# A change to a kernel

A Trainium2 kernel in raw Bass. Each change is traced through the code before it is run; then its result is given, and at the end why.

## The inputs

From the reference program:

~~~python
D_MODEL = 1024
BATCH = 1
SEQ = 128
DEPTH = 2
DEC_BATCH = 1
DEC_SEQ = 256
PAST_LEN = 128
GRID_W = 64
A_WIDTH = D_MODEL // 4
B_WIDTH = D_MODEL // 4
C_WIDTH = D_MODEL // 2
MIX_WIDTH = A_WIDTH + B_WIDTH + C_WIDTH
N_HEADS_ATTN = 8
HEAD_DIM = C_WIDTH // N_HEADS_ATTN
POOL_WINDOWS = (2, 4, 8, 16)
N_POOL_GROUPS = 4
POOL_GROUP_C = B_WIDTH // N_POOL_GROUPS
NA_ROWS_MAX = 8
NA_COLS = 16
NA_QB = NA_COLS
NA_KB = 2 * NA_COLS
PEER_HEADS = 8
PEER_KEYS = 128
PEER_EXPERTS = PEER_KEYS * PEER_KEYS
PEER_TOPK = 16
PEER_QDIM = 256
PEER_HALF = PEER_QDIM // 2
PEER_CHUNK = 128
IN_COLS = 3 * A_WIDTH + B_WIDTH + 3 * C_WIDTH
IN_SPLITS = [A_WIDTH, 2 * A_WIDTH, 3 * A_WIDTH, 3 * A_WIDTH + B_WIDTH,
             3 * A_WIDTH + B_WIDTH + C_WIDTH, 3 * A_WIDTH + B_WIDTH + 2 * C_WIDTH]
N_MOD = 6
EPS = 1e-6
NEG_INF = -1e30
kernel_name = 'hybrid_conv_pool_natten_peer_diffusion_step'
_drawn_inputs = setup_inputs
def setup_inputs(seed: int = 0) -> dict:
    key = jax.random.key(seed)
    ks = jax.random.split(key, 21)
    nrm = jax.random.normal
    f32 = jnp.float32
    D = D_MODEL
    return {
        'x_prompt': nrm(ks[0], (BATCH, SEQ, D), f32),
        'x_sample': nrm(ks[1], (DEC_BATCH, DEC_SEQ, D), f32),
        'c': nrm(ks[2], (DEC_BATCH, D), f32),
        'cache_k': nrm(ks[3], (DEC_BATCH, DEPTH, N_HEADS_ATTN, PAST_LEN, HEAD_DIM), f32),
        'cache_v': nrm(ks[4], (DEC_BATCH, DEPTH, N_HEADS_ATTN, PAST_LEN, HEAD_DIM), f32),
        'c_ctx': nrm(ks[5], (D,), f32),
        'norm1_g': 1.0 + 0.1 * nrm(ks[6], (DEPTH, D), f32),
        'norm2_g': 1.0 + 0.1 * nrm(ks[7], (DEPTH, D), f32),
        'w_ada': nrm(ks[8], (DEPTH, D, N_MOD * D), f32) * (0.5 * D ** -0.5),
        'b_ada': 0.02 * nrm(ks[9], (DEPTH, N_MOD * D), f32),
        'w_in': nrm(ks[10], (DEPTH, D, IN_COLS), f32) * D ** -0.5,
        'conv_w': nrm(ks[11], (DEPTH, 3, A_WIDTH), f32) * 3 ** -0.5,
        'pool_w': nrm(ks[12], (DEPTH, N_POOL_GROUPS, POOL_GROUP_C, POOL_GROUP_C), f32) * POOL_GROUP_C ** -0.5,
        'pool_scale': 1.0 + 0.1 * nrm(ks[13], (DEPTH, B_WIDTH), f32),
        'rpb': 0.1 * nrm(ks[14], (DEPTH, N_HEADS_ATTN, 2 * NA_ROWS_MAX - 1, 2 * NA_COLS - 1), f32),
        'w_out': nrm(ks[15], (DEPTH, MIX_WIDTH, D), f32) * MIX_WIDTH ** -0.5,
        'peer_wq': nrm(ks[16], (DEPTH, D, PEER_HEADS * PEER_QDIM), f32) * D ** -0.5,
        'peer_subkeys': nrm(ks[17], (DEPTH, PEER_HEADS, 2, PEER_KEYS, PEER_HALF), f32) * PEER_HALF ** -0.5,
        'peer_u': nrm(ks[18], (DEPTH, PEER_EXPERTS, D), f32) * D ** -0.5,
        'peer_v': nrm(ks[19], (DEPTH, PEER_EXPERTS, D), f32) * 0.5,
        'final_g': 1.0 + 0.1 * nrm(ks[20], (D,), f32),
    }
def setup_inputs(seed=0):
    import zlib
    import numpy as np
    out = dict(_drawn_inputs(seed))
    spreads = {}
    factors = {'rpb': 7.575}
    for name, (base, spread) in spreads.items():
        noise = np.random.default_rng([zlib.crc32(name.encode()), seed]).standard_normal(out[name].shape)
        drawn = base * np.exp(spread * noise) if base else spread * noise
        out[name] = __import__('jax').numpy.asarray(drawn.astype(out[name].dtype))
    for name, factor in factors.items():
        out[name] = (out[name] * factor).astype(out[name].dtype)
    return out
~~~

## The kernel

This version passes the check below. Parts that the changes do not touch are left out, as marked.

~~~python
from contextlib import ExitStack
import numpy as np
import concourse.bass as bass
from concourse import mybir
F32 = mybir.dt.float32
F32R = mybir.dt.float32r
U32 = mybir.dt.uint32
BF16 = mybir.dt.bfloat16
ALU = mybir.AluOpType
ACT = mybir.ActivationFunctionType
AX = mybir.AxisListType
P = 128
D = 1024
KC = D // P
DEPTH = 2
TCTX, TLAT = 128, 256
T = TCTX + TLAT
TB = T // P
SEGS = ((0, TCTX), (TCTX, T))
EPS = 1e-6
WCOLS = 256
AW = D // 4
CW = D // 2
NH, HD = 8, 64
SCALE = HD ** -0.5
GRID = 64
ROWS = TLAT // GRID
NCOLS = 16
DR, DC = 15, 31
TPW = 2 * GRID - 1
KEYS = TLAT + 128
PAD = 8
PW = T + 4 * PAD
SEG_AT = (PAD, TCTX + 3 * PAD)
PH, TOPK, NK = 8, 16, 128
HP = 2 * PH
NB = NK
G = 4
NG = NB // G
NEG = -3.0e38
ROW_ADA, ROW_G1, ROW_G2, ROW_PS, ROW_CONV, ROW_FG, NROWS = 0, 48, 56, 64, 66, 72, 80
SH1, SC1, GT1, SH2, SC2, GT2 = (KC * i for i in range(6))
C_ID, C_ONE, C_IOTA, C_FLIP, C_MASK, C_RCNT = 0, 128, 256, 384, 512, 576
NCONST = C_RCNT + 2 * T
# ... lines 45 to 50 left out
W_PER = W_SK0 + 2
WR = 4
U_PER = NB // 2
V_PER = 2 * NG
SP_OUT0, SP_WQ0 = 2 * N_IN, 2 * (N_IN + N_OUT)
N_SPLIT = SP_WQ0 + 2 * N_WQ
assert W_PER % WR == 0 and U_PER % WR == 0 and V_PER % WR == 0
FILLS = (W_PER + U_PER + V_PER) // WR
ADA_TURN = 18
OUT_AHEAD = 21
TOPK_STEPS, GATE_STEPS = 16, 16
EXP_STEP = 11
PIECES = 8
ALONE = NB - 8
ROUTE_STEPS = 15
BASE = 16512
class Signal:
    def __init__(self, nc, ctx, name, per, credit=0):
        self.sem = ctx.enter_context(nc.semaphore(name))
        self.per, self.credit = per, credit
    def at(self, l, k):
        return l * self.per + (self.credit + k)
class Chain:
    def __init__(self, eng, sig, base, per):
        self.eng, self.sem, self.base, self.per, self.n = eng, sig.sem, base, per, 0
    def then(self, ins, passed=None):
        self.n += 1
        ins.then_inc(self.sem, 1)
        self.eng.wait_ge(self.sem, self.base + self.n)
        if passed is not None:
            self.eng.sem_inc(passed.sem, 1)
    def close(self):
        assert self.n == self.per, (self.n, self.per)
def build(nc, x_prompt, x_sample, c, cache_k, cache_v, c_ctx, norm1_g, norm2_g, w_ada, b_ada, w_in, conv_w,
# ... lines 85 to 87 left out
    place = [BASE]
    def at(name, shape, dtype=F32, offset=None):
        size = (2 if dtype == BF16 else 4) * int(np.prod(shape[1:]))
        if offset is None:
            offset = place[0]
            place[0] += -(-size // 32) * 32
        assert offset + size <= nc.sbuf_usable_end, (name, offset + size)
        return nc.alloc_sbuf_tensor_at(name, list(shape), dtype, offset=offset)
# ... lines 96 to 100 left out
    vecs = at("vecs", [P, NROWS])
    silu_c = at("silu_c", [P, KC, 32])
    mods = at("mods", [P, 6 * KC, 2])
    gs = at("gs", [P, 2, KC, 2])
# ... lines 105 to 128 left out
    norm_t = at("norm_t", [P, 3, T])
# ... lines 130 to 168 left out
    ps = ctx.enter_context(nc.psum_tensor([P, 8, 512], F32))
    tab_dram = nc.dram_tensor("bias_scratch", (NH * DR, TPW), F32)
    gate_dram = nc.dram_tensor("gate_scratch", (NK, P, T), F32).ap()
    act_dram = nc.dram_tensor("act_scratch", (NB, P, T), F32).ap()
# ... lines 173 to 179 left out
    def S(name, per, credit=0):
        return Signal(nc, ctx, name, per, credit)
# ... lines 182 to 189 left out
    vec_tr = S("vec_tr", 1, credit=1)
    vec_rdy = S("vec_rdy", 1)
    w_ld = [S(f"w_ld{i}", 16 * FILLS) for i in range(WR)]
    mix_ld = S("mix_ld", 16)
    iota_rdy = S("iota_rdy", 0)
    w_used = S("w_used", W_PER)
    sq_rdy = S("sq_rdy", 2 * KC)
    sum_mm = S("sum_mm", 2)
    var_rdy = S("var_rdy", 2)
    std_rdy = S("std_rdy", 2)
    xn_rdy = S("xn_rdy", 2 * 4)
    h_rdy = S("h_rdy", 2 * 4)
    norm_ch = S("norm_ch", 2 * 5)
    ada_evac = S("ada_evac", 2)
    ada_tr = S("ada_tr", 2)
    mods_rdy = S("mods_rdy", 2)
    mods_ch = S("mods_ch", 2)
    sh_rdy = S("sh_rdy", 3 * 4)
    sl_rdy = S("sl_rdy", 3 * 4)
    ch_rdy = S("ch_rdy", N_SPLIT)
    cl_rdy = S("cl_rdy", N_SPLIT)
    pj_mm = S("pj_mm", 22)
    pj_evac = S("pj_evac", 22, credit=2)
    kc_mm = S("kc_mm", 1)
    kc_evac = S("kc_evac", 1)
# ... lines 215 to 229 left out
    NU = 3 * NH
# ... lines 231 to 255 left out
    NQ = T // 4
# ... lines 257 to 262 left out
    ut_mm = S("ut_mm", 2 * NB)
# ... lines 264 to 273 left out
    NV = 2 * NB
# ... lines 275 to 288 left out
    block = ctx.enter_context(nc.Block())
    def seg_cols(v):
        return slice(SEGS[v][0], SEGS[v][1])
    def ada_tile(slot):
        return wring[:, slot].rearrange("p k n -> p (k n)").rearrange("p (k n) -> p k n", k=KC // 2)
    def split_tile(M):
        if M < SP_OUT0:
            return W_IN0 + M // 2
        if M < SP_WQ0:
            return W_OUT0 + (M - SP_OUT0) // 2
        return W_WQ0 + (M - SP_WQ0) // 2
    def split_source(M):
        return wring[:, split_tile(M) % WR, :, (M % 2) * P:(M % 2 + 1) * P]
    def unit(n):
        head, b = divmod(n, 3)
        return head, b, (3 if b else 1), slice(b * P, (b + 1) * P)
    def s_bank(n):
        return (0, 1, 6)[n % 3]
    def output_units(eng, unit_step):
        with eng.Fori(0, NG // 2 - 1) as i:
            for n in range(4 * G):
                unit_step(i, n, False)
        for n in range(4 * G):
            unit_step(NG // 2 - 1, n, True)
    @block.sync
    def _(sp):
# ... lines 315 to 320 left out
        with sp.Fori(0, DEPTH) as l:
# ... lines 322 to 326 left out
            sp.dma_start(vec_nat[ROW_CONV:ROW_CONV + 6], conv_w[l].rearrange("w (k p) -> (w k) p", p=P)) \
              .then_inc(vec_ld.sem, 16)
            sp.dma_start(vec_nat[ROW_FG:ROW_FG + 8], final_g.rearrange("(k p) -> k p", p=P)) \
              .then_inc(vec_ld.sem, 16)
            for n in range(W_PER):
                for first, count, ada in ((0, N_ADA1, 0), (W_ADA2, N_ADA2, N_ADA1)):
                    if first <= n < first + count:
                        cols, half = divmod(n - first + ada, 2)
                        tile = w_ada[l, half * (D // 2):(half + 1) * (D // 2)].rearrange(
                            "(k p) n -> p k n", p=P)[:, :, cols * 512:(cols + 1) * 512]
                        dst = ada_tile(n % WR)
                for first, count, src in ((W_IN0, N_IN, w_in), (W_OUT0, N_OUT, w_out), (W_WQ0, N_WQ, peer_wq)):
                    if first <= n < first + count:
                        tile = src[l].rearrange("(k p) n -> p k n", p=P)[:, :, (n - first) * WCOLS:
                                                                         (n - first + 1) * WCOLS]
                        dst = wring[:, n % WR]
                if n >= W_SK0:
                    tile = peer_subkeys[l].rearrange("h q k d -> k (h q) d")[:, (n - W_SK0) * 8:
                                                                             (n - W_SK0 + 1) * 8]
                    dst = wring[:, n % WR].rearrange("p k n -> p (k n)")[:, 0:8 * P] \
                        .rearrange("p (s d) -> p s d", s=8)
                if n < WR:
                    sp.wait_ge(vlo_rdy.sem, vlo_rdy.at(l, G * (n + 1 - WR)))
                else:
                    sp.wait_ge(w_used.sem, w_used.at(l, n + 1 - WR))
                sp.dma_start(dst, tile).then_inc(w_ld[n % WR].sem, 16)
            def load_u(n, slot):
                sp.dma_start(wring[:, slot].rearrange("p k n -> p (k n)").rearrange("p (b d) -> p b d", b=2),
                             peer_u[l, bass.ds(n * (2 * P), 2 * P)].rearrange("(b p) d -> p b d", b=2)) \
                  .then_inc(w_ld[slot].sem, 16)
            def store_gates(tb, piece):
                keys = slice(piece * (NK // PIECES), (piece + 1) * (NK // PIECES))
                sp.dma_start(gate_dram[keys, :, bass.ds(tb * P, P)].rearrange("a b t -> b a t"), g_all[:, keys]) \
                  .then_inc(g_st.sem, 16)
            for n in range(WR):
                sp.wait_ge(w_used.sem, w_used.at(l, W_PER + n + 1 - WR))
                load_u(n, n)
            def more_u(i, gates_of=None, piece=0):
                for s in range(WR):
                    sp.wait_ge(ut_mm.sem, ut_mm.at(l, 0) + (i * (4 * WR) + 4 * (s + 1 - WR)))
                    load_u(i * WR + s, s)
                    if gates_of is not None:
                        store_gates(gates_of, piece + s)
            more_u(1)
            more_u(2)
            with sp.Fori(0, TB) as tb:
                more_u(tb * 4 + 3)
                more_u(tb * 4 + 4)
                sp.wait_ge(gq_evac.sem, gq_evac.at(l, 0) + (tb + 1) * (NQ // TB))
                more_u(tb * 4 + 5, tb, 0)
                more_u(tb * 4 + 6, tb, WR)
            more_u(4 * TB + 3)
            def load_ga(g, buf):
                for dst, src in ((gate2, gate_dram), (act2, act_dram)):
                    sp.dma_start(dst[:, buf], src[bass.ds(g * G, G)].rearrange("b e t -> e b t")) \
                      .then_inc(ga_ld[buf].sem, 16)
            def load_v(g, half, slot):
                sp.dma_start(wring[:, slot].rearrange("p k n -> p (k n)").rearrange("p (b d) -> p b d", b=G),
                             peer_v[l, bass.ds(g * (G * P), G * P), half * 512:(half + 1) * 512]
                             .rearrange("(b p) d -> p b d", b=G)).then_inc(w_ld[slot].sem, 16)
# ... lines 387 to 390 left out
            load_ga(1, 1)
            for n in range(WR):
                sp.wait_ge(ut_mm.sem, ut_mm.at(l, 2 * NB + 4 * (n + 1 - WR)))
                load_v(n // 2, n % 2, n)
            sp.wait_ge(act_st.sem, act_st.at(l, 16 * NB))
            sp.sem_inc(sp_passed.sem, 1)
            def group_loads(g, n, ga=True):
                if ga:
                    sp.wait_ge(w32_rdy.sem, l * NB + (g - 1) * G)
                    load_ga(g, n)
                for half in range(2):
                    slot = 2 * n + half
                    sp.wait_ge(vlo_rdy.sem, l * NV + (g * (2 * G) + (G * (half - 3) + vlo_rdy.credit)))
                    load_v(g, half, slot)
# ... lines 405 to 412 left out
    def _(pool):
        pool.sem_inc(act_free.sem, act_free.credit)
        nc.gpsimd.memset(silu_c[:], 0.0).then_inc(zero_rdy.sem, 1)
        with pool.Fori(0, DEPTH) as l:
# ... lines 417 to 450 left out
            nc.gpsimd.tensor_tensor(bias_v, bias_v, colmask.unsqueeze(1).to_broadcast([P, 2 * NH * ROWS, GRID]),
                                    ALU.add).then_inc(bias_rdy.sem, 1)
            pool.wait_ge(pj_evac.sem, pj_evac.at(l, 22))
            pool.sem_inc(pool_passed.sem, 1)
# ... lines 455 to 462 left out
            def store_acts(first, last):
                with pool.Fori(first // 2, last // 2) as i:
                    for b in range(2):
                        pool.wait_ge(gelu_rdy.sem, l * NB + (i * 2 + (b + 1 + gelu_rdy.credit)))
                        pool.sem_inc(pool_passed.sem, 1)
                        pool.dma_start(act_dram[i * 2 + b], act_h[:, b]).then_inc(act_st.sem, 16)
                        pool.wait_ge(act_st.sem, (l * NB + (i * 2 + (b + 1))) * 16)
                        pool.sem_inc(act_free.sem, 1)
# ... lines 471 to 476 left out
    def _(pe):
        for sig in (vec_tr, gq_mm, h_mm, v_mm):
            pe.sem_inc(sig.sem, sig.credit)
        def sums(N, blocks):
            for k in blocks:
                pe.wait_ge(sq_rdy.sem, N * KC + (k + 1))
                last = nc.tensor.matmul(ps[:, 5, 0:T], ones, h[:, k], start=(k == 0), stop=(k == KC - 1))
                if k == KC - 1:
                    last.then_inc(sum_mm.sem, 1)
# ... lines 486 to 494 left out
        with pe.Fori(0, DEPTH) as l:
# ... lines 496 to 500 left out
            def tile_in(n):
                pe.wait_ge(w_ld[n % WR].sem, w_ld[n % WR].at(l, 16 * (n // WR + 1)))
                return wring[:, n % WR]
            def modulation(n, t, banks):
                tile_in(n)
                w = ada_tile(n % WR)
                cols, half = divmod(t, 2)
                out = slice((cols % 4) * P, (cols % 4 + 1) * P)
                for k in range(KC // 2):
                    for j in range(4):
                        last = nc.tensor.matmul(ps[32 * j:32 * j + 32, banks[cols // 4], out],
                                                silu_c[:, half * (KC // 2) + k], w[:, k, j * P:(j + 1) * P],
                                                start=(half == 0 and k == 0),
                                                stop=(half == 1 and k == KC // 2 - 1))
                last.then_inc(w_used.sem, 1)
            def modulation_turned(part_, banks):
                pe.wait_ge(ada_evac.sem, ada_evac.at(l, part_ + 1))
                for i, bank in enumerate(banks):
                    for k in range(4):
                        at_ = (4 * i + k) * P
                        last = nc.tensor.transpose(ps[:, bank, k * P:(k + 1) * P], mod_raw[:, at_:at_ + P], ident)
                last.then_inc(ada_tr.sem, 1)
            for n in range(N_ADA1):
                modulation(n, n, (6,))
            modulation_turned(0, (6,))
            def columns_split(M):
                pe.wait_ge(cl_rdy.sem, cl_rdy.at(l, M + 1))
                if M % 2:
                    pe.sem_inc(w_used.sem, 1)
            def column_blocks(first, count, mm, evac, moving, after=None):
                for m in range(count):
                    columns_split(first + m)
                    pe.wait_ge(evac.sem, evac.at(l, m - 1))
                    for k in range(KC):
                        if m == 0 and k % 2 == 0:
                            pe.wait_ge(sl_rdy.sem, sl_rdy.at(l, 4 * moving + k // 2 + 1))
                        for n, (w, hx) in enumerate(((u_hi, h_lo), (u_hi, h_hi), (u_lo, h_hi))):
                            last = nc.tensor.matmul(ps[:, m % 2, 0:T], w[:, m % 2, k], hx[:, k],
                                                    start=(k == 0 and n == 0), stop=(k == KC - 1 and n == 2))
                    last.then_inc(mm.sem, 1)
                    if after is not None:
                        after(m)
            column_blocks(0, 16, pj_mm, pj_evac, 0)
            for n in range(2):
                columns_split(16 + 2 * n)
                columns_split(17 + 2 * n)
                for tb in range(TB):
                    m = 16 + n * TB + tb
                    cols = slice(tb * P, (tb + 1) * P)
                    out = ps[:, m % 2, 0:WCOLS].rearrange("p (b n) -> p b n", b=2)
                    pe.wait_ge(pj_evac.sem, pj_evac.at(l, m - 1))
                    for k in range(KC):
                        for i, (hx, w) in enumerate(((h_lo, u_hi), (h_hi, u_hi), (h_hi, u_lo))):
                            last = nc.tensor.matmul(out, hx[:, k, cols], w[:, :, k],
                                                    start=(k == 0 and i == 0), stop=(k == KC - 1 and i == 2))
                    last.then_inc(pj_mm.sem, 1)
            pe.wait_ge(pj_evac.sem, pj_evac.at(l, 16))
            pe.wait_ge(std_rdy.sem, std_rdy.at(l, 1))
            for k in range(4):
                last = nc.tensor.transpose(ps[:, 5, k * P:(k + 1) * P], kT[:, k, 0:P], ident)
            last.then_inc(kc_mm.sem, 1)
            pe.wait_ge(cache_ld.sem, cache_ld.at(l, 32))
            pe.wait_ge(mods_rdy.sem, mods_rdy.at(l, 1))
            for k in range(4):
                last = nc.tensor.transpose(ps[:, 6, k * P:(k + 1) * P], cK[:, k * P:(k + 1) * P], ident)
            last.then_inc(ck_mm.sem, 1)
            pe.wait_ge(poolw_ld.sem, poolw_ld.at(l, 64))
            pe.wait_ge(vec_rdy.sem, vec_rdy.at(l, 1))
            pe.wait_ge(pd_rdy.sem, pd_rdy.at(l, 1))
            for b, bank in enumerate((4, 7)):
# ... lines 571 to 576 left out
            def scores(n):
# ... lines 578 to 582 left out
                if b == 0:
                    nc.tensor.matmul(ps[:, bank, 0:P], q, kT[rows, head // 2, 0:TCTX], start=True, stop=True) \
                        .then_inc(s_mm.sem, 1)
                else:
                    nc.tensor.matmul(ps[:, bank, 0:TLAT], flip, bias[:, b - 1, head], start=True, stop=False)
                    nc.tensor.matmul(ps[:, bank, 0:TLAT], q, kT[rows, head // 2, TCTX:T], start=False, stop=True)
# ... lines 589 to 593 left out
            for n in range(NU + 1):
                if n + 2 < NU:
                    scores(n + 2)
                if n < N_ADA2:
                    modulation(W_ADA2 + n, n, (4, 7))
                if n == ADA_TURN:
                    modulation_turned(1, (4, 7))
# ... lines 601 to 634 left out
            def route_scores(tb):
                for n in range(4):
                    if tb:
                        pe.wait_ge(sc_evac.sem, sc_evac.at(l, 4 * (tb - 1) + n + 1))
                    for k in range(4):
                        hp = 4 * n + k
                        last = nc.tensor.matmul(ps[:, n, k * P:(k + 1) * P], pq[:, hp, tb * P:(tb + 1) * P],
                                                skT[:, hp], start=True, stop=True)
                    last.then_inc(sc_mm.sem, 1)
# ... lines 644 to 647 left out
            def hidden_step(jb, s, transpose=True):
                J = l * NB + (jb * 8 + s)
                if transpose:
                    slot, b = ((s + 1) // 2) % WR, (s + 1) % 2
                    if b == 0:
                        pe.wait_ge(w_ld[slot].sem, (l * FILLS + (jb + (W_PER // WR + (s + 1) // 8 + 1))) * 16)
                    rows = wring[:, slot].rearrange("p k n -> p (k n)")
                    for hh in range(2):
                        pe.wait_ge(ulo_rdy.sem, 2 * J + (hh + 3))
                        for k in range(4):
                            at_ = b * D + (4 * hh + k) * P
                            last = nc.tensor.transpose(ps[:, 3 + hh, k * P:(k + 1) * P], rows[:, at_:at_ + P], ident)
                        last.then_inc(ut_mm.sem, 1)
                if s >= 0:
                    pe.wait_ge(ulo_rdy.sem, 2 * J + (2 + ulo_rdy.credit))
# ... lines 663 to 670 left out
            with pe.Fori(0, TB) as tb:
# ... lines 672 to 677 left out
                with pe.Fori(0, GATE_STEPS // 8) as i:
                    for s in range(8):
                        hidden_step(tb * 4 + (i + 2), s)
                        for a in range(2):
                            Q = (l * TB + tb) * (P // 4) + (i * 16 + (2 * s + a))
# ... lines 683 to 694 left out
            def unit_step(i, n, last_units):
                M = l * NV + (i * (4 * G) + n)
# ... lines 697 to 704 left out
                for tb in range(TB):
                    cols = slice(tb * P, (tb + 1) * P)
                    for k, (w, v) in enumerate(((w_hi, v_lo), (w_hi, v_hi), (w_lo, v_hi))):
                        last = nc.tensor.matmul(ps[:, bank + tb], w[:, group * G + b, cols], v[:, n % 4],
                                                start=(b == 0 and k == 0), stop=(b == G - 1 and k == 2))
                last.then_inc(v_mm.sem, 1)
            pe.wait_ge(gq_evac.sem, gq_evac.at(l, NQ))
            pe.wait_ge(pk_evac.sem, pk_evac.at(l, TB))
            pe.sem_inc(pe_passed.sem, 1)
            output_units(pe, unit_step)
            for k in range(KC):
                pe.wait_ge(ac_evac.sem, ac_evac.at(l, 2 * NG))
                pe.wait_ge(xa_evac.sem, xa_evac.at(l, k - 1))
                for tb in range(TB):
                    last = nc.tensor.transpose(ps[:, k % 2, tb * P:(tb + 1) * P], acc[:, tb, k * P:(k + 1) * P],
                                               ident)
                last.then_inc(xa_mm.sem, 1)
        sums(2 * DEPTH, range(KC))
        pe.wait_ge(h_rdy.sem, 4 * (2 * DEPTH + 1))
        for n in range(2 * TB):
            tb, half = divmod(n, 2)
            bank = (0, 1, 2, 3, 4, 6)[n]
            for k in range(4):
                last = nc.tensor.transpose(ps[:, bank, k * P:(k + 1) * P], h[:, half * 4 + k, tb * P:(tb + 1) * P],
                                           ident)
            last.then_inc(fo_mm.sem, 1)
    @block.scalar
    def _(act):
        for sig in (pj_evac, exp_rdy, t_evac, o_evac, pq_evac, s_next, gq_evac, gelu_rdy):
            act.sem_inc(sig.sem, sig.credit)
        def squares(x_in, l, rise, blocks=range(KC)):
            for k in blocks:
                act.wait_ge(x_in.sem, x_in.at(l, rise + k + 1))
                nc.scalar.activation(h[:, k], x[:, k], ACT.Square).then_inc(sq_rdy.sem, 1)
        def root(N):
            act.wait_ge(var_rdy.sem, N + 1)
            nc.scalar.activation(norm_t[:, 1], norm_t[:, 0], ACT.Sqrt).then_inc(std_rdy.sem, 1)
        def high(l, i, src, pair):
            blocks = slice(2 * pair, 2 * pair + 2)
            nc.scalar.copy(h_hi[:, blocks], src[:, blocks]).then_inc(sh_rdy.sem, 1)
        def columns_high(l, M):
            n = split_tile(M)
            act.wait_ge(w_ld[n % WR].sem, w_ld[n % WR].at(l, 16 * (n // WR + 1)))
            nc.scalar.copy(u_hi[:, M % 2], split_source(M)).then_inc(ch_rdy.sem, 1)
        def norm(N, l, which):
            if which is not None:
                act.wait_ge(mods_rdy.sem, mods_rdy.at(l, which + 1))
            for k in range(KC):
                if k % 2 == 0:
                    act.wait_ge(xn_rdy.sem, N * 4 + (k // 2 + 1))
                if which is None:
                    last = nc.scalar.activation(h[:, k], h[:, k], ACT.Copy, scale=vecs[:, ROW_FG + k:ROW_FG + k + 1])
                else:
                    shift = (SH1, SH2)[which]
                    for v in range(2):
                        last = nc.scalar.activation(h[:, k, seg_cols(v)], h[:, k, seg_cols(v)], ACT.Identity,
                                                    scale=gs[:, which, k, v:v + 1],
                                                    bias=mods[:, shift + k, v:v + 1])
                if k % 2:
                    last.then_inc(h_rdy.sem, 1)
                    if which is not None and k >= 3:
                        act.wait_ge(h_rdy.sem, h_rdy.at(l, 4 * which + k // 2))
                        high(l, 2 * which, h, k // 2 - 1)
            if which is not None:
                act.wait_ge(h_rdy.sem, h_rdy.at(l, 4 * which + 4))
                high(l, 2 * which, h, 3)
        for n in range(2 * TB):
            tb, half = divmod(n, 2)
            act.wait_ge(xi_mm.sem, n + 1)
            nc.scalar.copy(x[:, half * 4:half * 4 + 4, tb * P:(tb + 1) * P],
                           ps[:, n].rearrange("p (k t) -> p k t", t=P)).then_inc(xi_evac.sem, 1)
        act.wait_ge(c_tr.sem, 1)
        act.wait_ge(zero_rdy.sem, 1)
        nc.scalar.activation(silu_c[:, :, 0:2], ps[:, 7, 0:16].rearrange("p (v k) -> p k v", v=2), ACT.Silu) \
            .then_inc(silu_rdy.sem, 1)
        with act.Fori(0, DEPTH) as l:
            act.wait_ge(xi_evac.sem, 2 * TB)
            squares(xa_evac, l, -KC)
            act.wait_ge(vec_tr.sem, vec_tr.at(l, 1))
            nc.scalar.copy(vecs[:], ps[:, 7, 0:NROWS]).then_inc(vec_rdy.sem, 1)
            root(2 * l)
            act.wait_ge(w_used.sem, w_used.at(l, N_ADA1))
            nc.scalar.copy(mod_raw[:, 0:4 * P], ps[:, 6]).then_inc(ada_evac.sem, 1)
            columns_high(l, 0)
            columns_high(l, 1)
            norm(2 * l, l, 0)
            for m in range(22):
                act.wait_ge(pj_mm.sem, pj_mm.at(l, m + 1))
# ... lines 793 to 795 left out
                elif m < 8:
                    if m == 6:
                        act.wait_ge(pad_rdy.sem, pad_rdy.at(l, 1))
                    for v in range(2):
                        w = SEGS[v][1] - SEGS[v][0]
                        last = nc.scalar.copy(pool_in[:, m - 6, SEG_AT[v]:SEG_AT[v] + w], src[:, seg_cols(v)])
                elif m < 12:
                    last = nc.scalar.activation(qT[:, m - 8], src, ACT.Copy, scale=SCALE)
                elif m < 16:
                    last = nc.scalar.copy(kT[:, m - 12], src)
                else:
                    n, tb = divmod(m - 16, TB)
                    last = nc.scalar.copy(vN[:, tb, n * WCOLS:(n + 1) * WCOLS], ps[:, m % 2, 0:WCOLS])
# ... lines 809 to 877 left out
            def hidden_step(jb, s, transpose=True, gelu=True):
                J = l * NB + (jb * 8 + s)
# ... lines 880 to 885 left out
                if transpose:
                    for hh in range(2):
                        act.wait_ge(ut_mm.sem, 2 * J + (hh + 3))
                        act.wait_ge(h_mm.sem, J + h_mm.credit)
                        nc.scalar.copy(u_hi[:, (s + 1) % 2, 4 * hh:4 * hh + 4],
                                       ps[:, 3 + hh].rearrange("p (k e) -> p k e", e=P)).then_inc(uhi_rdy.sem, 1)
            hidden_step(0, -1, gelu=False)
            def last_gelu(jb):
                act.wait_ge(h_mm.sem, l * NB + (jb * 8 + h_mm.credit))
                act.wait_ge(act_free.sem, l * NB + jb * 8)
                nc.scalar.activation(act_h[:, 1], ps[:, 6, 0:T], ACT.Gelu_apprx_tanh).then_inc(gelu_rdy.sem, 1)
            with act.Fori(0, TB) as tb:
# ... lines 898 to 908 left out
                with act.Fori(0, GATE_STEPS // 8) as i:
                    for s in range(8):
                        hidden_step(tb * 4 + (i + 2), s)
                        for a in range(2):
                            Q = (l * TB + tb) * (P // 4) + (i * 16 + (2 * s + a))
# ... lines 914 to 921 left out
            def v_hi_step(i, n, lap=0):
                M = l * NV + (i * (4 * G) + n)
                n = n % (4 * G)
                tile = n // G
                act.wait_ge(w_ld[tile].sem, (l * FILLS + (i + ((W_PER + U_PER) // WR + 1 + lap))) * 16)
                act.wait_ge(v_mm.sem, M + 1)
                nc.scalar.copy(v_hi[:, n % 4], wring[:, tile].rearrange("p k n -> p (k n)")
                               [:, (n % G) * 512:(n % G + 1) * 512]).then_inc(vhi_rdy.sem, 1)
            def w_hi_step(B, at_, p):
                act.wait_ge(w32_rdy.sem, l * NB + (B + 1))
                nc.scalar.copy(w_hi[:, at_], w32[:, p]).then_inc(whi_rdy.sem, 1)
# ... lines 933 to 939 left out
            def unit_step(i, n, last_units):
                if not (last_units and n >= 4 * G - 2):
                    v_hi_step(i, n + 2, (n + 2) // (4 * G))
                if n % 2 == 0 and not (last_units and n >= 2 * G):
                    b = n // 2 + G
                    w_hi_step(i * (2 * G) + b, b % (2 * G), b % 2)
            output_units(act, unit_step)
        squares(xa_evac, DEPTH, -KC)
        root(2 * DEPTH)
        norm(2 * DEPTH, None, None)
        for n in range(2 * TB):
            tb, half = divmod(n, 2)
            bank = (0, 1, 2, 3, 4, 6)[n]
            act.wait_ge(fo_mm.sem, n + 1)
            nc.scalar.copy(y_nat[:, tb, half * 512:(half + 1) * 512], ps[:, bank]).then_inc(fo_evac.sem, 1)
    @block.vector
    def _(dve):
        for sig in (xo_evac, ulo_rdy, vlo_rdy, ac_evac, xa_evac):
            dve.sem_inc(sig.sem, sig.credit)
        V = nc.vector
        def norm(N):
            ch = Chain(dve, norm_ch, N * 5, 5)
            var, std, r = norm_t[:, 0], norm_t[:, 1], norm_t[:, 2]
            dve.wait_ge(sum_mm.sem, N + 1)
            V.tensor_scalar(var, ps[:, 5, 0:T], 1.0 / D, EPS, ALU.mult, ALU.add).then_inc(var_rdy.sem, 1)
            dve.wait_ge(std_rdy.sem, N + 1)
            ch.then(V.reciprocal(r, std))
            ch.then(V.tensor_tensor(std, r, r, ALU.mult))
            ch.then(V.tensor_tensor(std, std, var, ALU.mult))
            ch.then(V.tensor_scalar(std, std, -0.5, 1.5, ALU.mult, ALU.add))
            ch.then(V.tensor_tensor(r, r, std, ALU.mult))
            ch.close()
            for k in range(0, KC, 2):
                V.tensor_tensor(h[:, k:k + 2], x[:, k:k + 2], r.unsqueeze(1).to_broadcast([P, 2, T]), ALU.mult) \
                    .then_inc(xn_rdy.sem, 1)
        def add_gated(gate_row, bank, k, evac):
            for v in range(2):
                last = V.scalar_tensor_tensor(x[:, k, seg_cols(v)], ps[:, bank, seg_cols(v)],
                                              mods[:, gate_row + k, v:v + 1], x[:, k, seg_cols(v)],
                                              ALU.mult, ALU.add)
            last.then_inc(evac.sem, 1)
        dve.wait_ge(const_ld.sem, 48)
        V.tensor_copy(iota4[:], iota.unsqueeze(2).to_broadcast([P, P, 4])).then_inc(iota_rdy.sem, 1)
        with dve.Fori(0, DEPTH) as l:
            norm(2 * l)
            def modulation(which, banks, scale, gain):
                dve.wait_ge(ada_tr.sem, ada_tr.at(l, which + 1))
                dve.wait_ge(vec_rdy.sem, vec_rdy.at(l, 1))
                ch = Chain(dve, mods_ch, mods_ch.at(l, which), 1)
                for i, bank in enumerate(banks):
                    rows = slice(16 * (which + i), 16 * (which + i + 1))
                    last = V.tensor_tensor(mods[:, rows], ps[:, bank].rearrange("p (j v) -> p j v", v=32)[:, :, 0:2],
                                           vecs[:, rows].unsqueeze(2).to_broadcast([P, 16, 2]), ALU.add)
                ch.then(last)
                ch.close()
                V.scalar_tensor_tensor(gs[:, which], mods[:, scale:scale + KC], 1.0,
                                       vecs[:, gain:gain + KC].unsqueeze(2).to_broadcast([P, KC, 2]),
                                       ALU.add, ALU.mult).then_inc(mods_rdy.sem, 1)
            modulation(0, (6,), SC1, ROW_G1)
            def low(i, src, pair):
                blocks = slice(2 * pair, 2 * pair + 2)
                dve.wait_ge(sh_rdy.sem, sh_rdy.at(l, 4 * i + pair + 1))
                V.tensor_tensor(h_lo[:, blocks], src[:, blocks], h_hi[:, blocks].bitcast(F32), ALU.subtract) \
                    .then_inc(sl_rdy.sem, 1)
            def columns_low(M):
                dve.wait_ge(ch_rdy.sem, ch_rdy.at(l, M + 1))
                V.tensor_tensor(u_lo[:, M % 2], split_source(M), u_hi[:, M % 2].bitcast(F32), ALU.subtract) \
                    .then_inc(cl_rdy.sem, 1)
            columns_low(0)
            columns_low(1)
            for pair in range(4):
                low(0, h, pair)
            for M in range(2, 10):
                columns_low(M)
            dve.wait_ge(pj_evac.sem, pj_evac.at(l, 6))
            ch = Chain(dve, conv_ch, conv_ch.at(l, 0), 4)
            ch.then(V.tensor_tensor(conv_u[:], branch[:, 4:6], branch[:, 0:2], ALU.mult))
            columns_low(10)
            def tap(w, b):
                return vecs[:, ROW_CONV + 2 * w + b:ROW_CONV + 2 * w + b + 1]
            for b in range(2):
                last = V.tensor_scalar(y[:, b], conv_u[:, b], tap(1, b), None, ALU.mult)
            ch.then(last)
            columns_low(11)
            for w, to, of in ((0, 1, 0), (2, 0, 1)):
                for b in range(2):
                    for lo, hi in SEGS:
                        n = hi - lo - 1
                        out = y[:, b, lo + to:lo + to + n]
                        last = V.scalar_tensor_tensor(out, conv_u[:, b, lo + of:lo + of + n], tap(w, b), out,
                                                      ALU.mult, ALU.add)
                ch.then(last)
                columns_low(12 if w == 0 else 13)
            ch.close()
            V.tensor_tensor(y[:, 0:2], y[:, 0:2], branch[:, 2:4], ALU.mult)
            dve.wait_ge(pj_evac.sem, pj_evac.at(l, 8))
            ch = Chain(dve, pool_ch, pool_ch.at(l, 0), 6)
            ch.then(V.tensor_tensor(pool_s[:, :, 1:PW], pool_in[:, :, 0:PW - 1], pool_in[:, :, 1:PW], ALU.add))
            columns_low(14)
            ch.then(V.tensor_tensor(pool_r[:, :, 2:PW - 1], pool_s[:, :, 1:PW - 2], pool_s[:, :, 3:PW], ALU.add))
            columns_low(15)
            ch.then(V.tensor_tensor(pool_s[:, 1, 4:PW - 3], pool_r[:, 1, 2:PW - 5], pool_r[:, 1, 6:PW - 1], ALU.add))
            ch.then(V.tensor_tensor(pool_r[64:P, 1, 8:PW - 7], pool_s[64:P, 1, 4:PW - 11], pool_s[64:P, 1, 12:PW - 3],
                                    ALU.add))
            columns_low(16)
            ch.then(V.tensor_copy(pool_s[64:P, :, PAD:PW - PAD], pool_r[64:P, :, PAD:PW - PAD]))
            dve.wait_ge(mix_ld.sem, mix_ld.at(l, 16))
            for v, (lo, hi) in enumerate(SEGS):
                cols = slice(SEG_AT[v], SEG_AT[v] + hi - lo)
                last = V.tensor_tensor(pool_d[:, :, lo:hi], pool_s[:, :, cols], rcnt[:, :, lo:hi], ALU.mult)
            ch.then(last)
            ch.close()
            columns_low(17)
            for v, (lo, hi) in enumerate(SEGS):
                cols = slice(SEG_AT[v], SEG_AT[v] + hi - lo)
                last = V.tensor_tensor(pool_d[:, :, lo:hi], pool_d[:, :, lo:hi], pool_in[:, :, cols], ALU.subtract)
            last.then_inc(pd_rdy.sem, 1)
            columns_low(18)
            columns_low(19)
            dve.wait_ge(pool_mm.sem, pool_mm.at(l, 1))
            for b, bank in enumerate((4, 7)):
                last = V.tensor_scalar(y[:, 2 + b], ps[:, bank, 0:T], vecs[:, ROW_PS + b:ROW_PS + b + 1], None,
                                       ALU.mult)
            last.then_inc(branch_rdy.sem, 1)
            ch = Chain(dve, att_ch, att_ch.at(l, 0), 2 * NU)
            for n in range(NU + 1):
                if n < NU:
                    head, b, _, _ = unit(n)
                    keys = P if b == 0 else KEYS
                    dve.wait_ge(s_mm.sem, s_mm.at(l, n + 1))
                    ch.then(V.reduce_max(stat[:, n % 3, 0:1], ps[:, s_bank(n), 0:keys], AX.X))
                    V.tensor_scalar(stat[:, n % 3, 1:2], stat[:, n % 3, 0:1], -1.0, None, ALU.mult) \
                        .then_inc(nmax_rdy.sem, 1)
                if n == ADA_TURN + 2:
                    modulation(1, (4, 7), SC2, ROW_G2)
                if n == 2:
                    low(1, y, 0)
# ... lines 1077 to 1079 left out
                if n == OUT_AHEAD:
                    columns_low(SP_OUT0)
                    columns_low(SP_OUT0 + 1)
                if n >= 1:
                    m = n - 1
                    keys = P if unit(m)[1] == 0 else KEYS
                    dve.wait_ge(exp_rdy.sem, exp_rdy.at(l, m + 1))
                    ch.then(V.reciprocal(stat[:, m % 3, 3:4], stat[:, m % 3, 2:3]))
                    V.tensor_scalar(pr[:, m % 3, 0:keys], pr[:, m % 3, 0:keys], stat[:, m % 3, 3:4], None,
                                    ALU.mult).then_inc(pr_rdy.sem, 1)
            ch.close()
            low(1, y, 3)
            for k in range(KC):
                dve.wait_ge(xo_mm.sem, xo_mm.at(l, k + 1))
                add_gated(GT1, k % 2, k, xo_evac)
                columns_low(SP_OUT0 + 2 + k)
            norm(2 * l + 1)
            for pair in range(4):
                low(2, h, pair)
            for M in range(SP_WQ0 + 2, N_SPLIT):
                columns_low(M)
            def hidden_step(jb, s):
                J = l * NB + (jb * 8 + s)
                for hh in range(2):
                    dve.wait_ge(uhi_rdy.sem, 2 * J + (hh + 3))
                    part_ = slice(4 * hh, 4 * hh + 4)
                    V.tensor_tensor(u_lo[:, (s + 1) % 2, part_], ps[:, 3 + hh].rearrange("p (k e) -> p k e", e=P),
                                    u_hi[:, (s + 1) % 2, part_].bitcast(F32), ALU.subtract) \
                        .then_inc(ulo_rdy.sem, 1)
            hidden_step(0, -1)
            with dve.Fori(0, TB) as tb:
                B = l * TB + tb
# ... lines 1112 to 1137 left out
                ch.then(V.tensor_tensor(cand, tops[:, :, 0].unsqueeze(3).to_broadcast([P, PH, TOPK, TOPK]),
                                        tops[:, :, 1].unsqueeze(2).to_broadcast([P, PH, TOPK, TOPK]), ALU.add))
                V.tensor_copy(top_i[:], top_iu[:])
                hidden_step(tb * 4, 5)
# ... lines 1142 to 1204 left out
                with dve.Fori(0, GATE_STEPS // 8) as i:
                    for s in range(8):
                        for a in range(2):
                            Q = B * (P // 4) + (i * 16 + (2 * s + a))
                            tok = bass.ds(i * 64 + (8 * s + 4 * a), 4)
                            def per_token(row):
                                return pickT[:, row, tok].unsqueeze(1).to_broadcast([P, P, 4])
# ... lines 1212 to 1223 left out
            def v_lo_step(i, n):
                M = l * NV + (i * (4 * G) + n)
                n = n % (4 * G)
                dve.wait_ge(vhi_rdy.sem, M + 1)
                V.tensor_tensor(v_lo[:, n % 4], wring[:, n // G].rearrange("p k n -> p (k n)")
                                [:, (n % G) * 512:(n % G + 1) * 512], v_hi[:, n % 4].bitcast(F32),
                                ALU.subtract).then_inc(vlo_rdy.sem, 1)
            def w_mult(B, buf, b, p):
                V.tensor_tensor(w32[:, p], act2[:, buf, b], gate2[:, buf, b], ALU.mult).then_inc(w32_rdy.sem, 1)
            def w_lo_step(B, at_, p):
                dve.wait_ge(whi_rdy.sem, l * NB + (B + 1))
                V.tensor_tensor(w_lo[:, at_], w32[:, p], w_hi[:, at_].bitcast(F32), ALU.subtract) \
                    .then_inc(wlo_rdy.sem, 1)
# ... lines 1237 to 1248 left out
            def add_sums(i, e):
                half = e % 2
                dve.wait_ge(v_mm.sem, l * NV + (i * (4 * G) + (G * (e + 1) + v_mm.credit)))
                dve.wait_ge(ac_evac.sem, l * (2 * NG) + (i * 4 + (e + 1)))
                for tb in range(TB):
                    cols = slice(half * 512, (half + 1) * 512)
                    last = V.tensor_tensor(acc[:, tb, cols], acc[:, tb, cols], ps[:, 3 * half + tb], ALU.add)
                last.then_inc(ac_evac.sem, 1)
            def unit_step(i, n, last_units):
                next_w = n % 2 == 0 and not (last_units and n >= 2 * G)
                b = n // 2 + G
                B = i * (2 * G) + b
                if next_w:
# ... lines 1262 to 1264 left out
                    w_mult(B, buf, b % G, b % 2)
                if not (last_units and n >= 4 * G - 2):
                    v_lo_step(i, n + 2)
                if next_w:
                    w_lo_step(B, b % (2 * G), b % 2)
                if n % G == 1 and n >= G:
                    add_sums(i, n // G - 1)
                if n == 4 * G - 1:
                    add_sums(i, 3)
            output_units(dve, unit_step)
            for k in range(KC):
                dve.wait_ge(xa_mm.sem, xa_mm.at(l, k + 1))
                add_gated(GT2, k % 2, k, xa_evac)
        norm(2 * DEPTH)
    ctx.close()
def constants():
    out = np.zeros((P, NCONST), np.float32)
    out[:, C_ID:C_ID + P] = np.eye(P)
    m = np.arange(P)
    out[m // GRID * GRID + GRID - 1 - m % GRID, C_FLIP + m] = 1.0
    out[:, C_ONE:C_ONE + P] = 1.0
    out[:, C_IOTA:C_IOTA + P] = np.arange(P)
    q = GRID - 1 - np.arange(P)[:, None] % GRID
    k = np.arange(GRID)[None, :]
    start = np.clip(q - NCOLS // 2, 0, GRID - NCOLS)
    out[:, C_MASK:C_MASK + GRID] = np.where((k >= start) & (k < start + NCOLS), 0.0, -1e30)
    for b in range(2):
        for half in range(2):
            w = 2 ** (2 * b + half + 1)
            for lo, hi in SEGS:
                t, n = np.arange(hi - lo), hi - lo
                count = np.clip(t + w - 1 - w // 2, 0, n - 1) - np.clip(t - w // 2, 0, n - 1) + 1
                out[64 * half:64 * half + 64, C_RCNT + b * T + lo:C_RCNT + b * T + hi] = 1.0 / count
    return out
INS = ["x_prompt", "x_sample", "c", "cache_k", "cache_v", "c_ctx", "norm1_g", "norm2_g", "w_ada", "b_ada",
       "w_in", "conv_w", "pool_w", "pool_scale", "rpb", "w_out", "peer_wq", "peer_subkeys", "peer_u",
       "peer_v", "final_g"]
OUTS = [(1, TCTX, D), (1, TLAT, D), (1, DEPTH, NH, TCTX, HD), (1, DEPTH, NH, TCTX, HD)]
def kernel(**inputs):
# ... lines 1304 to 1309 left out
    for name in INS + ["consts"]:
        a = _np.ascontiguousarray(constants() if name == "consts" else inputs[name])
        arrays[f"in_{name}_dram"] = a
        args.append(nc.dram_tensor(f"in_{name}_dram", a.shape, _mybir.dt.from_np(a.dtype), kind="ExternalInput").ap())
    for i, shape in enumerate(OUTS):
        args.append(nc.dram_tensor(f"out_{i}_dram", shape, F32, kind="ExternalOutput").ap())
# ... lines 1316 to 1319 left out
~~~

## The check

Each version is built for the chip and then run in the instruction-level simulator with its race detector on. The run must end, and the outputs must be finite and agree with the reference within bounds. A version can fail by a data race, a semaphore race, a deadlock, NaN or inf, wrong values, a read of memory that it has not written, or a refusal by the build. The simulator fills memory that was never written with NaN and refuses most reads of bytes that still belong to an earlier tile. The race detector takes semaphore waits and drains, with what follows from them, as order. Queue order serves between TensorE's matmuls and transposes, except in the row-tile case below; on another engine it does not order a compute instruction's write after an earlier compute instruction's read, whatever the distance. It also counts as data races, when nothing orders them, two engines on one PSUM bank and 32-partition quadrant, reads included; two matmuls from different row tiles of one tiling mode into one bank and quadrant; and two Pool instructions in which different Q7 cores both read or both write the same 16 partitions, the cores being counted from each operand's start partition. A wait on an engine's compute instruction covers its earlier compute instructions. Most reads of SBUF or PSUM bytes last written under another tensor's name are refused, padding included.

## Change 1, to the kernel above

~~~diff
--- before.py
+++ after.py
@@ -199,6 +199,7 @@
     std_rdy = S("std_rdy", 2)
     xn_rdy = S("xn_rdy", 2 * 4)
     h_rdy = S("h_rdy", 2 * 4)
+    hv_rdy = S("hv_rdy", 2 * 4)
     norm_ch = S("norm_ch", 2 * 5)
     ada_evac = S("ada_evac", 2)
     ada_tr = S("ada_tr", 2)
@@ -366,6 +367,7 @@
                     sp.wait_ge(ut_mm.sem, ut_mm.at(l, 0) + (i * (4 * WR) + 4 * (s + 1 - WR)))
                     load_u(i * WR + s, s)
                     if gates_of is not None:
+                        sp.wait_ge(ut_mm.sem, ut_mm.at(l, 0) + (i * (4 * WR) + 4 * (s + 1 - WR) + 2))
                         store_gates(gates_of, piece + s)
             more_u(1)
             more_u(2)
@@ -555,7 +557,7 @@
                                                     start=(k == 0 and i == 0), stop=(k == KC - 1 and i == 2))
                     last.then_inc(pj_mm.sem, 1)
             pe.wait_ge(pj_evac.sem, pj_evac.at(l, 16))
-            pe.wait_ge(std_rdy.sem, std_rdy.at(l, 1))
+            pe.wait_ge(xn_rdy.sem, xn_rdy.at(l, 1))
             for k in range(4):
                 last = nc.tensor.transpose(ps[:, 5, k * P:(k + 1) * P], kT[:, k, 0:P], ident)
             last.then_inc(kc_mm.sem, 1)
@@ -721,6 +723,7 @@
                 last.then_inc(xa_mm.sem, 1)
         sums(2 * DEPTH, range(KC))
         pe.wait_ge(h_rdy.sem, 4 * (2 * DEPTH + 1))
+        pe.wait_ge(hv_rdy.sem, 4 * (2 * DEPTH + 1))
         for n in range(2 * TB):
             tb, half = divmod(n, 2)
             bank = (0, 1, 2, 3, 4, 6)[n]
@@ -749,9 +752,9 @@
         def norm(N, l, which):
             if which is not None:
                 act.wait_ge(mods_rdy.sem, mods_rdy.at(l, which + 1))
-            for k in range(KC):
-                if k % 2 == 0:
-                    act.wait_ge(xn_rdy.sem, N * 4 + (k // 2 + 1))
+            for pair in range(4):
+                k = 2 * pair
+                act.wait_ge(xn_rdy.sem, N * 4 + (pair + 1))
                 if which is None:
                     last = nc.scalar.activation(h[:, k], h[:, k], ACT.Copy, scale=vecs[:, ROW_FG + k:ROW_FG + k + 1])
                 else:
@@ -760,14 +763,11 @@
                         last = nc.scalar.activation(h[:, k, seg_cols(v)], h[:, k, seg_cols(v)], ACT.Identity,
                                                     scale=gs[:, which, k, v:v + 1],
                                                     bias=mods[:, shift + k, v:v + 1])
-                if k % 2:
-                    last.then_inc(h_rdy.sem, 1)
-                    if which is not None and k >= 3:
-                        act.wait_ge(h_rdy.sem, h_rdy.at(l, 4 * which + k // 2))
-                        high(l, 2 * which, h, k // 2 - 1)
-            if which is not None:
-                act.wait_ge(h_rdy.sem, h_rdy.at(l, 4 * which + 4))
-                high(l, 2 * which, h, 3)
+                last.then_inc(h_rdy.sem, 1)
+                if which is not None:
+                    act.wait_ge(h_rdy.sem, N * 4 + (pair + 1))
+                    act.wait_ge(hv_rdy.sem, N * 4 + (pair + 1))
+                    high(l, 2 * which, h, pair)
         for n in range(2 * TB):
             tb, half = divmod(n, 2)
             act.wait_ge(xi_mm.sem, n + 1)
@@ -957,21 +957,40 @@
         for sig in (xo_evac, ulo_rdy, vlo_rdy, ac_evac, xa_evac):
             dve.sem_inc(sig.sem, sig.credit)
         V = nc.vector
-        def norm(N):
+        def norm(N, which, before=None):
             ch = Chain(dve, norm_ch, N * 5, 5)
-            var, std, r = norm_t[:, 0], norm_t[:, 1], norm_t[:, 2]
+            var, t, r = norm_t[:, 0], norm_t[:, 1], norm_t[:, 2]
             dve.wait_ge(sum_mm.sem, N + 1)
             V.tensor_scalar(var, ps[:, 5, 0:T], 1.0 / D, EPS, ALU.mult, ALU.add).then_inc(var_rdy.sem, 1)
             dve.wait_ge(std_rdy.sem, N + 1)
-            ch.then(V.reciprocal(r, std))
-            ch.then(V.tensor_tensor(std, r, r, ALU.mult))
-            ch.then(V.tensor_tensor(std, std, var, ALU.mult))
-            ch.then(V.tensor_scalar(std, std, -0.5, 1.5, ALU.mult, ALU.add))
-            ch.then(V.tensor_tensor(r, r, std, ALU.mult))
+            ch.then(V.reciprocal(r, t))
+            ch.then(V.tensor_tensor(t, r, r, ALU.mult))
+            ch.then(V.tensor_tensor(t, t, var, ALU.mult))
+            ch.then(V.tensor_scalar(t, t, -0.5, 1.5, ALU.mult, ALU.add))
+            ch.then(V.tensor_tensor(r, r, t, ALU.mult))
             ch.close()
-            for k in range(0, KC, 2):
+            def gains(pair):
+                k = 2 * pair + 1
+                dve.wait_ge(xn_rdy.sem, N * 4 + (pair + 1))
+                if which is None:
+                    last = V.tensor_scalar(h[:, k], h[:, k], vecs[:, ROW_FG + k:ROW_FG + k + 1], None, ALU.mult)
+                else:
+                    shift = (SH1, SH2)[which]
+                    for v in range(2):
+                        last = V.tensor_scalar(h[:, k, seg_cols(v)], h[:, k, seg_cols(v)], gs[:, which, k, v:v + 1],
+                                               mods[:, shift + k, v:v + 1], ALU.mult, ALU.add)
+                last.then_inc(hv_rdy.sem, 1)
+            for pair in range(4):
+                k = 2 * pair
                 V.tensor_tensor(h[:, k:k + 2], x[:, k:k + 2], r.unsqueeze(1).to_broadcast([P, 2, T]), ALU.mult) \
                     .then_inc(xn_rdy.sem, 1)
+                if before is None and pair >= 1:
+                    gains(pair - 1)
+            if before is not None:
+                before()
+                for pair in range(3):
+                    gains(pair)
+            gains(3)
         def add_gated(gate_row, bank, k, evac):
             for v in range(2):
                 last = V.scalar_tensor_tensor(x[:, k, seg_cols(v)], ps[:, bank, seg_cols(v)],
@@ -981,7 +1000,6 @@
         dve.wait_ge(const_ld.sem, 48)
         V.tensor_copy(iota4[:], iota.unsqueeze(2).to_broadcast([P, P, 4])).then_inc(iota_rdy.sem, 1)
         with dve.Fori(0, DEPTH) as l:
-            norm(2 * l)
             def modulation(which, banks, scale, gain):
                 dve.wait_ge(ada_tr.sem, ada_tr.at(l, which + 1))
                 dve.wait_ge(vec_rdy.sem, vec_rdy.at(l, 1))
@@ -995,7 +1013,6 @@
                 V.scalar_tensor_tensor(gs[:, which], mods[:, scale:scale + KC], 1.0,
                                        vecs[:, gain:gain + KC].unsqueeze(2).to_broadcast([P, KC, 2]),
                                        ALU.add, ALU.mult).then_inc(mods_rdy.sem, 1)
-            modulation(0, (6,), SC1, ROW_G1)
             def low(i, src, pair):
                 blocks = slice(2 * pair, 2 * pair + 2)
                 dve.wait_ge(sh_rdy.sem, sh_rdy.at(l, 4 * i + pair + 1))
@@ -1005,8 +1022,11 @@
                 dve.wait_ge(ch_rdy.sem, ch_rdy.at(l, M + 1))
                 V.tensor_tensor(u_lo[:, M % 2], split_source(M), u_hi[:, M % 2].bitcast(F32), ALU.subtract) \
                     .then_inc(cl_rdy.sem, 1)
-            columns_low(0)
-            columns_low(1)
+            def ahead():
+                modulation(0, (6,), SC1, ROW_G1)
+                columns_low(0)
+                columns_low(1)
+            norm(2 * l, 0, before=ahead)
             for pair in range(4):
                 low(0, h, pair)
             for M in range(2, 10):
@@ -1093,7 +1113,7 @@
                 dve.wait_ge(xo_mm.sem, xo_mm.at(l, k + 1))
                 add_gated(GT1, k % 2, k, xo_evac)
                 columns_low(SP_OUT0 + 2 + k)
-            norm(2 * l + 1)
+            norm(2 * l + 1, 1)
             for pair in range(4):
                 low(2, h, pair)
             for M in range(SP_WQ0 + 2, N_SPLIT):
@@ -1275,7 +1295,7 @@
             for k in range(KC):
                 dve.wait_ge(xa_mm.sem, xa_mm.at(l, k + 1))
                 add_gated(GT2, k % 2, k, xa_evac)
-        norm(2 * DEPTH)
+        norm(2 * DEPTH, None)
     ctx.close()
 def constants():
     out = np.zeros((P, NCONST), np.float32)
~~~

### Trace

1. Hunks in order.
   - A new semaphore `hv_rdy`.
   - `more_u` waits for `ut_mm` plus 2 before each gate store.
   - PE's `std_rdy` wait before the `kT` transposes becomes an `xn_rdy` wait.
   - PE's final transposes also wait for `hv_rdy` >= 20.
   - ACT's `norm` scales only the even `h` blocks, increments `h_rdy` per pair, then waits `h_rdy` and `hv_rdy` before `high`.
   - DVE's `norm` takes `which` and `before`, and gains `gains(pair)` for the odd `h` blocks, reading `gs`, `mods` or `vecs`.
   - `norm(2 * l)` and `modulation(0, ...)` move: modulation and the first two `columns_low` run inside `ahead`, between the `xn` writes and the gains.
   - The calls `norm(2 * l + 1, 1)` and `norm(2 * DEPTH, None)` follow the new signature.

2. `hv_rdy` counts. Each DVE norm increments it 4 times, and N = 0..4 gives 20 in all. ACT waits for `N * 4 + (pair + 1)`: 1..4 for N=0, 9..12 for N=2, 17..20 not needed since `which` is None. PE's final wait is 4 * 5 = 20. `h_rdy` also rises 4 per norm: 4, 8, ..., 20. Only DVE increments `hv_rdy` and only ACT increments `h_rdy`, so the counts agree.

3. Can the gate-store wait hang? For tb=0, i=5, s=0 it asks 80 - 12 + 2 = 70 above the layer base. For i=6, s=3 it asks 96 + 2 = 98. The transposes run one block ahead: after the 32 hidden steps of tb=0 the count is 66, and after 16 more it is 98. So the last store's wait is met at the end of the next 16 top-k steps. The tile needed for block 48 is 24, which is loaded at i=6, s=0, before that wait. For tb=2, i=14, s=3 the wait is 226, below 256. The wait for freeing `g_all` is in left-out lines and parts of `hidden_step` are left out; on the printed lines no cycle appears.

4. PE's moved wait: `xn_rdy.at(l, 1)` is 1 for l=0 and 9 for l=1, the first increment of norm 2l. DVE issues it after `var` is read out of bank 5 and after the chain wait. That covers the bank 5 read before the transposes into bank 5. Those increments need only sums and the root, so PE does not block on itself.

5. `h` ownership. `xn` writes `h[:, k:k + 2]`. ACT then touches block 2*pair, DVE block 2*pair+1, so they are disjoint. `gains` waits `xn_rdy` >= N*4+pair+1 on DVE itself, which orders its in-place read after the `xn` write. `high` reads both blocks after `h_rdy` and `hv_rdy`. `low` reads both after `sh_rdy`, and ACT's `hv_rdy` wait precedes that increment, so DVE's own odd writes are covered through ACT.

6. Operand legality. `V.tensor_scalar(..., gs[:, which, k, v:v + 1], mods[:, shift + k, v:v + 1], ALU.mult, ALU.add)` has two pointer scalars, both F32. The Trainium skill's page on DVE scalar operands requires two pointer scalars to share a dtype; they do. Everything lies in SBUF from partition 0.

7. Deadlock in norm 0? DVE: four `xn` writes, then `modulation` waits `ada_tr` and `vec_rdy`, then `ch_rdy` for M=0 and 1. ACT issues the `vecs` copy, root, the `mod_raw` copy, and `columns_high` 0 and 1 before its `norm`, so all of these arrive. ACT then waits `mods_rdy`, which DVE has already issued. No cycle.

8. Are `mods` and `gs` ordered before DVE's new reads of them? For `mods`, `ch.then(last)` increments `mods_ch` and DVE waits on it, covering all the additions. For `gs`, the writer is `V.scalar_tensor_tensor(gs[:, which], ...).then_inc(mods_rdy.sem, 1)`, with no DVE wait after it. The old reader was ACT, behind `act.wait_ge(mods_rdy.sem, ...)`. The new reader is DVE.

9. The DVE waits between that write and `gains(0)` at l=0 are:
   - `ch_rdy` >= 1 and >= 2. ACT's `columns_high(l, 0)` and `(l, 1)` stand before `norm(2 * l, l, 0)`, so before ACT's `mods_rdy` wait; their own wait is `w_ld`. They do not follow the `gs` write.
   - `xn_rdy` >= 1. All four increments come from DVE instructions issued before `modulation`, so they say nothing about `gs`.
   
   The first `gains(0)` reads `gs[:, 0, 1, 0:1]` as a pointer scalar. Between them are two `columns_low` subtractions on the same queue, neither of whose `cl_rdy` increments DVE awaits. `gains(1)` and `gains(2)` wait only `xn_rdy` >= 2 and 3, and `gains(3)` `xn_rdy` >= 4; none reaches the `gs` write.

10. Could queue order serve? The Trainium skill's VectorE page says that the DRAIN does not make a same-engine read-after-write safe, with a `[P,1]` scalar as its stale case; it adds that one intervening op removed the staleness on the chip. So silicon may well return correct values here. The check, however, takes semaphore waits and drains as order, and names queue order as serving only TensorE. The kernel itself uses `Chain` between dependent DVE steps, and `add_sums` awaits its own `ac_evac` although other DVE instructions stand between successive additions to the same `acc` half. Intervening instructions thus supply no wait, and the pair on `gs` stays unordered.

11. For comparison, `which` = 1: `modulation(1, ...)` runs at n=22. Later chain waits in the attention loop cover its `gs` write well before `norm(2 * l + 1, 1)`. The final norm reads `vecs`, written by ACT and awaited through `vec_rdy` each layer. The fault is limited to norm 2l, at l=0 first and l=1 again.

12. Weighing. Counts, deadlock, legality and `h` ownership close. The unordered `gs` write and read on VectorE is the same on every schedule and comes in the first layer's first norm, before any output. The forecast is a data race on `gs`. The remaining doubt is whether the detector lets two intervening VectorE instructions count as order for a read after a write.

Verdict before the run: it fails with a data race (chance of passing: 10 in 100).

### Result

The version failed with a data race.

~~~text
RaceCondition: Single-core race (core 0)
READ(gs_57) without proper synchronization with prior op WRITE(gs_57) which is DVE instruction #13, but this READ is only synchronized with DVE instructions through #12.
Prior Instruction I-9160 : DVE TensorScalarPtr wait:S[mods_ch]>=R[DVE_tmp_9123] out=[dt.float32@gs_57_set:[[32, 128], [1, 16]]] in=[dt.float32@mods_56_set+16:[[96, 128], [1, 16]], 1, dt.float32@vecs_54_set+48:[[80, 128], [1, 8], [0, 2]]] op0=AluOpType.add reverse0=False op1=AluOpType.mult reverse1=False apply_transpose=False is_tensor_scalar_addr=False is_scalar_tensor_tensor=True is_tensor_tensor_scan=False negate_second_output=False  update:S[mods_rdy]++1
Current Instruction I-9176 : DVE TensorScalarPtr wait:S[xn_rdy]>=R[DVE_tmp_9173] out=[dt.float32@h_51_set+384:[[3072, 128], [1, 128]]] in=[dt.float32@h_51_set+384:[[3072, 128], [1, 128]], dt.float32@gs_57_set+2:[[32, 128], [1, 1]], dt.float32@mods_56_set+2:[[96, 128], [1, 1]]] op0=AluOpType.mult reverse0=False op1=AluOpType.add reverse1=False apply_transpose=False is_tensor_scalar_addr=False is_scalar_tensor_tensor=False is_tensor_tensor_scan=False negate_second_output=False 
~~~

## Trying a fix

Steps 8 and 9 already found it: I-9160 is the `gs` write that is DVE instruction #13, and I-9176 is `gains(0)` reading `gs` behind only `xn_rdy`, ordered through #12. DVE needs its own wait on `mods_rdy`, in `ahead` before every gain.

~~~diff
--- before.py
+++ after.py
@@ -1027,4 +1027,5 @@
                 columns_low(0)
                 columns_low(1)
+                dve.wait_ge(mods_rdy.sem, mods_rdy.at(l, 1))
             norm(2 * l, 0, before=ahead)
             for pair in range(4):
~~~

`mods_rdy` rises twice a layer, so `mods_rdy.at(l, 1)` is 1 and then 3: exactly the increment of this layer's `modulation(0, ...)`, issued earlier on the same queue. The wait cannot hang and covers the `gs` write before all four gains. Norm 2l+1 has later attention chain waits behind its own write. The remaining risk is a second fault in the added gate-store waits or the `h` split, where left-out lines matter; the printed counts close. Chance of passing: 85 in 100.

The patched version passed the check.

The run confirms that one DVE wait on `mods_rdy` before the gains of norm 2l orders the `gs` read; it was not run on a chip. The patch cures the fault and keeps the whole change. It gives up only the freedom of `gains(0)` to start before the `gs` write completes. `gains` itself would be another place to mend. The added gate-store waits passed with the rest and were not tested alone.

## Why change 1 failed

The check's text gives the rule: semaphore waits and drains, with what follows from them, are order, and queue order is named as serving only between TensorE instructions. So it does not order a VectorE read after an earlier VectorE write.

Before the change the only printed reader of `gs` was ACT, behind its own `mods_rdy` wait, so DVE needed none.

On a chip, the Trainium skill's VectorE page measured a stale `[P,1]` scalar for consecutive instructions and found one intervening op removes it. Two stand here, so likely only the checker objects; not run.

The trace in hindsight. The forecast was right, and by the true cause. Steps 8 and 9 decided it, and both hold. Recounted: 70, 98 and 226 in step 3, the 66 after the first 32 hidden steps, and the 20 of `hv_rdy` all hold. One detail of step 11 is false: `modulation(1, ...)` stands under `n == ADA_TURN + 2`, which with `ADA_TURN = 18` is n=20, not 22. Its conclusion holds, since chain waits of the attention loop still follow. Step 3 rested in part on left-out lines; the patched version keeps that hunk and passes, so its wait does not hang in the simulator. Step 12's doubt is settled: two intervening VectorE instructions do not count as order for the detector. Step 10's remark about silicon stays not run.

To carry over. When work moves from one engine onto the engine that also produces its operands, list each operand's last writer and check that the new reader awaits, directly or through another engine, an increment on that write or on a later compute instruction of the writing engine, or that a drain stands between them. A wait kept only by the old consumer, or one that covers the instruction just before the write, does not serve.
